# A change to a kernel

A Trainium2 kernel in raw Bass. Each change is traced through the code before it is run; then its result is given, and at the end why.

## The inputs

From the reference program:

~~~python
D_MODEL = 1024
BATCH = 1
SEQ = 1024
DEPTH = 1
ATTN_HEADS = 8
ATTN_HEAD_DIM = 64
ATTN_V_DIM = 2 * ATTN_HEAD_DIM
ATTN_WIDTH = ATTN_HEADS * 2 * ATTN_HEAD_DIM
Q_BLOCK = 128
CONV_WIDTH = 512
CONV_K = 3
POOL_WINDOWS = (2, 4, 8, 16)
POOL_GROUP = 128
POOL_WIDTH = POOL_GROUP * len(POOL_WINDOWS)
N_BRANCH = 3
D_FF = -(-8 * D_MODEL // (3 * 256)) * 256
EPS = 1e-6
OFF_Q = 0
OFF_K = OFF_Q + ATTN_WIDTH
OFF_V = OFF_K + ATTN_WIDTH
OFF_CB = OFF_V + ATTN_WIDTH
OFF_CC = OFF_CB + CONV_WIDTH
OFF_CH = OFF_CC + CONV_WIDTH
OFF_POOL = OFF_CH + CONV_WIDTH
OFF_GATE = OFF_POOL + POOL_WIDTH
IN_COLS = OFF_GATE + N_BRANCH * D_MODEL
kernel_name = "hybrid_diffattn_conv_pool_gated"
_drawn_inputs = setup_inputs
def setup_inputs(seed: int = 0) -> dict:
    key = jax.random.key(seed)
    ks = jax.random.split(key, 24)
    f32 = jnp.float32
    nrm = lambda k, shape, fan_in: jax.random.normal(k, shape, f32) * fan_in ** -0.5
    gain = lambda k, shape: 1.0 + 0.02 * jax.random.normal(k, shape, f32)
    L, D = DEPTH, D_MODEL
    return {
        "x": jax.random.normal(ks[0], (BATCH, SEQ, D), f32),
        "g_pre_mix": gain(ks[1], (L, D)),
        "w_in": nrm(ks[2], (L, D, IN_COLS), D),
        "b_gate": 0.02 * jax.random.normal(ks[3], (L, N_BRANCH * D), f32),
        "lambda_q1": 0.1 * jax.random.normal(ks[4], (L, ATTN_HEAD_DIM), f32),
        "lambda_k1": 0.1 * jax.random.normal(ks[5], (L, ATTN_HEAD_DIM), f32),
        "lambda_q2": 0.1 * jax.random.normal(ks[6], (L, ATTN_HEAD_DIM), f32),
        "lambda_k2": 0.1 * jax.random.normal(ks[7], (L, ATTN_HEAD_DIM), f32),
        "subln_g": gain(ks[8], (L, ATTN_V_DIM)),
        "w_attn_proj": nrm(ks[9], (L, ATTN_WIDTH, D), ATTN_WIDTH),
        "conv_w": nrm(ks[10], (L, CONV_K, CONV_WIDTH), CONV_K),
        "w_conv_proj": nrm(ks[11], (L, CONV_WIDTH, D), CONV_WIDTH),
        "pool_w": nrm(ks[12], (L, len(POOL_WINDOWS), POOL_GROUP, POOL_GROUP), POOL_GROUP),
        "pool_scale": 1.0 + 0.1 * jax.random.normal(ks[13], (L, POOL_WIDTH), f32),
        "w_pool_proj": nrm(ks[14], (L, POOL_WIDTH, D), POOL_WIDTH),
        "w_out": nrm(ks[15], (L, D, D), D),
        "g_post_mix": gain(ks[16], (L, D)),
        "g_pre_ffn": gain(ks[17], (L, D)),
        "w_gate_up": nrm(ks[18], (L, D, 2 * D_FF), D),
        "w_down": nrm(ks[19], (L, D_FF, D), D_FF),
        "g_post_ffn": gain(ks[20], (L, D)),
    }
def setup_inputs(seed=0):
    import zlib
    import numpy as np
    out = dict(_drawn_inputs(seed))
    spreads = {}
    factors = {'b_gate': 8.0,
     'lambda_k1': 4.161,
     'lambda_q2': 4.429,
     'subln_g': 6.254,
     'g_post_mix': 3.472,
     'g_pre_ffn': 3.462,
     'g_post_ffn': 18.538,
     'pool_scale': 2.692}
    for name, (base, spread) in spreads.items():
        noise = np.random.default_rng([zlib.crc32(name.encode()), seed]).standard_normal(out[name].shape)
        drawn = base * np.exp(spread * noise) if base else spread * noise
        out[name] = __import__('jax').numpy.asarray(drawn.astype(out[name].dtype))
    for name, factor in factors.items():
        out[name] = (out[name] * factor).astype(out[name].dtype)
    return out
~~~

## The kernel

This version passes the check below. Parts that the changes do not touch are left out, as marked.

~~~python
import math
from contextlib import ExitStack, contextmanager
import concourse.bass as bass
from concourse import mybir
F32 = mybir.dt.float32
F32R = mybir.dt.float32r
ALU = mybir.AluOpType
ACT = mybir.ActivationFunctionType
AX_X = mybir.AxisListType.X
P = 128
HALF = 512
EPS = 1e-6
MASKED = -1e30
WINDOWS = (2, 4, 8, 16)
HH, LL = 0, 1
PASSES = ((HH, HH), (HH, LL), (LL, HH))
class Count:
    def __init__(self):
        self.first, self.step, self.turn = 0, 0, 0
    def at(self, plus=0):
        v = self.first + plus
        return self.turn * self.step + v if self.step else v
# ... lines 23 to 28 left out
    def next(self, by=1):
        self.first += by
@contextmanager
def turns(eng, n, advance):
    before = {c: c.first for c in advance}
    with eng.Fori(0, n) as turn:
# ... lines 35 to 37 left out
        for c, step in advance.items():
            assert c.first - before[c] == step, (c.first - before[c], step)
            c.first, c.step, c.turn = before[c] + n * step, 0, 0
def wait_for(eng, sem, value):
    if not isinstance(value, int) or value > 0:
        eng.wait_ge(sem, value)
# ... lines 44 to 47 left out
def build(nc, x, g_pre_mix, w_in, b_gate, lambda_q1, lambda_k1, lambda_q2, lambda_k2, subln_g,
          w_attn_proj, conv_w, w_conv_proj, pool_w, pool_scale, w_pool_proj, w_out, g_post_mix,
          g_pre_ffn, w_gate_up, w_down, g_post_ffn, out):
    _, S, D = x.shape
    HD = lambda_q1.shape[1]
    HV = 2 * HD
    HEADS = w_attn_proj.shape[1] // HV
# ... lines 55 to 57 left out
    TT = S // P
# ... lines 59 to 62 left out
    assert S == D == 2 * HALF and KT == TT == HEADS == 8 and HV == P and CT == len(WINDOWS) == 4 and FC == 11
# ... lines 64 to 74 left out
    with ctx:
# ... lines 76 to 81 left out
        RF = R2 + 65536
# ... lines 83 to 85 left out
        RM = RT + 4096
        RC = RM + 4 * 4096 + 32
        consts_at = [RC]
        def at(name, shape, dt, offset):
            return nc.alloc_sbuf_tensor_at(name, shape, dt, offset=offset)
# ... lines 91 to 111 left out
        vh = at("vh", [P, 2, 2, TT, HV], F32R, R2 + 32768)
        pt = at("pt", [P, 2, 2, TT, P], F32R, R2 + 49152)
        ya = at("ya", [P, 2, HEADS, S], F32R, R2)
# ... lines 115 to 140 left out
        diff = at("diff", [P, 2, S], F32, RF + 16384)
        gates_raw = at("gates_raw", [P, 2, S], F32, R2 + 16384)
        y_row = at("y_row", [P, 2, HV], F32, RF + 28672)
        junk_o = at("junk_o", [P, HV], F32, RF + 28672 + 1024)
        u_lo = at("u_lo", [P, HV], F32, RF + 28672 + 1536)
        u_row = at("u_row", [P, 2, HV], F32, RF + 28672 + 2048)
# ... lines 147 to 160 left out
        y_out = at("y_out", [P, 2, 2, S], F32R, RM)
# ... lines 162 to 174 left out
        ident = const("ident", [P, P])
# ... lines 176 to 178 left out
        scale_p = const("scale_p", [P, CT])
        over_t = const("over_t", [P, 16])
        first_w = const("first_w", [P, 16])
        g_sub = const("g_sub", [P, HV])
        minus_half = const("minus_half", [P, 1])
        ssq = const("ssq", [P, 2, 4])
        rstd = const("rstd", [P, 2, 4])
        lam_in = const("lam_in", [P, 4, HD])
        lam_dot = const("lam_dot", [P, 2])
        lam_exp = const("lam_exp", [P, 2])
        neg_lam = const("neg_lam", [P, 1])
        neg_max = const("neg_max", [P, 2, 2])
        sums = const("sums", [P, 4, 2])
        rsums = const("rsums", [P, 4, 2])
        d_scale = const("d_scale", [P, 2])
        o_ssq = const("o_ssq", [P, 2])
        o_scale = const("o_scale", [P, 2])
        assert consts_at[0] <= 229344, consts_at[0]
# ... lines 197 to 202 stand in the diff
            return k_other[s][:, :]
        def proj_bank(first, part):
            return (U_BANK, PROJ_BANK)[part % 2] if first else PROJ_BANK
        v_dram = nc.dram_tensor("v_scratch", (2, S, D), F32).ap()
        y_dram = nc.dram_tensor("y_scratch", (HEADS, P, 2 * S), F32).ap()
        x1_dram = nc.dram_tensor("x1_scratch", (S, D), F32).ap()
        gate_dram = nc.dram_tensor("gate_scratch", (3 * D, S), F32).ap()
        conv_dram = nc.dram_tensor("conv_scratch", (CW, S), F32).ap()
        u_dram = nc.dram_tensor("u_scratch", (4 * P, S), F32).ap()
        h0_dram = nc.dram_tensor("h0_scratch", (2 * P, S), F32).ap()
        s_dram = nc.dram_tensor("s_scratch", (7, FC * P, HALF), F32).ap()
        raw_landed = [sem(f"raw_landed{i}") for i in range(2)]
        first_landed = [sem(f"first_landed{i}") for i in range(KT)]
        w_hi, w_lo = sem("w_hi"), sem("w_lo")
        groups_done = sem("groups_done")
        evacuated = [sem(f"evacuated{i}") for i in range(4)]
        tr_done = [sem(f"tr_done{i}") for i in range(2)]
        tr_free = [sem(f"tr_free{i}") for i in range(2)]
        tr_hi = sem("tr_hi")
# ... lines 222 to 237 left out
        u_lo_ready, u_ready = sem("u_lo_ready"), sem("u_ready")
# ... lines 239 to 286 left out
        BANKS = ((4, 5, 6), (7, 0, 1))
        T_AT = {"T3": 1, "B11": 2, "B21": 3, "T2": 4, "T4": 5, "T1": 6, "B22": 7}
        def after(first, name):
            if first:
                return {"P7": 1, "P1": 2, "P2": 3, "P6": 4, "P4": 5, "P5": 6}[name]
            return {"P7": 1, "P1": 2, "P3 before": 3, "P2": 4, "P6": 5, "P4": 6, "P5": 7}[name]
# ... lines 293 to 302 left out
        def made(q, name):
            if q == 0:
                return {"P7": 1, "P1": 2, "P2": 3, "P6": 4, "P4": 5, "P5": 6}[name]
            return 7 * q - 1 + {"P7": 1, "P1": 2, "P3 before": 3, "P2": 4, "P6": 5, "P4": 6, "P5": 7}[name]
        def third_made(q):
            return made(q + 1, "P3 before") if q + 1 < NQ else 7 * NQ
        def quads_of(kinds, q):
            return sum(kind in kinds for kind, _, _ in XQ[:q])
        def part_of(buf, c, half, pad=0):
            return buf[:, c, pad + HALF * half:pad + HALF * (half + 1)]
# ... lines 313 to 324 left out
        S_ROW = {name: j for j, (name, _) in enumerate(DOWN)}
        A_PART = {"A11": 0, "A12": 2, "A22": 3}
        def wd_piece(name, c):
            if name in ("B11", "T3"):
                return grid[:, LL, c, 1] if c < 4 else grid[:, HH, c - 4, 1] if c < 8 else grid[:, HH, c - 8, 0]
            if name in ("B21", "T4"):
                return grid[:, LL, c, 0] if c < 4 else grid[:, HH, c, 0] if c < 8 else grid[:, LL, c - 4, 0]
            if name in ("B12", "T1"):
                return grid[:, HH, 4 + c, 1] if c < 4 else grid[:, LL, c, 1] if c < 8 else rf_pieces[:, c - 6]
# ... lines 334 to 336 left out
        WD_GROUPS = {("B11", 0): (0, 4, grid[:, LL, 0:4, 1]), ("B11", 1): (4, 8, grid[:, HH, 0:4, 1]),
                     ("B11", 2): (8, 11, grid[:, HH, 0:3, 0]), ("B21", 0): (0, 4, grid[:, LL, 0:4, 0]),
                     ("B21", 1): (4, 8, grid[:, HH, 4:8, 0]), ("B21", 2): (8, 11, grid[:, LL, 4:7, 0]),
                     ("B12", 0): (0, 4, grid[:, HH, 4:8, 1]), ("B12", 1): (4, 8, grid[:, LL, 4:8, 1]),
# ... lines 341 to 354 left out
        def v_part(m):
            return slice(2 * (m % 4), 2 * (m % 4) + 2), slice(HALF * (m // 4), HALF * (m // 4) + HALF)
# ... lines 357 to 362 left out
        def _(sp):
            n = Count()
            def load(src, cols=P):
                slot = n.slot(2)
                wait_apart(sp, sp_passed, w_lo, n.at(-1))
                dst = raw[:, slot, :]
                if cols:
                    dst = dst.rearrange("p (k c) -> p k c", c=cols)[:, 0:src.shape[1], :]
                sp.dma_start(dst, src).then_inc(raw_landed[slot], 16)
# ... lines 372 to 386 left out
            with turns(sp, (HEADS - 2) // 2, {n: 4}) as it:
# ... lines 388 to 392 left out
            for q, (kind, col, _) in enumerate(XQ):
                if q < 2:
                    for b in range(2):
                        sp.wait_ge(v_landed[b], 32 * HEADS // 2)
                    sp.wait_ge(tr_free[0], TT + HEADS * TT)
                    sp.wait_ge(tr_free[1], TT + HEADS * (TT + TT // 2))
# ... lines 399 to 438 left out
            def load_wd(name, j):
                c0, c1, dst = WD_GROUPS[name, j]
                rows = w_down[0].rearrange("(c f p) d -> f p c d", f=2, p=P)[int(name[1]) - 1]
                cols = slice(HALF * (int(name[2]) - 1), HALF * int(name[2]))
                sp.dma_start(dst, rows[:, c0:c1, cols]).then_inc(wd_landed[name, j][0], 16)
            def load_s(g):
# ... lines 445 to 447 left out
                src = s_dram[S_ROW[name], P * c:P * (c + 1), :]
                if name in A_PART:
                    if c:
                        sp.wait_ge(hf_stored[A_PART[name]], 16 * c)
                    else:
                        sp.wait_ge(first_stored, 32)
                        f, half = int(name[2]) - 1, int(name[1]) - 1
                        src = h0_dram[P * f:P * (f + 1), HALF * half:HALF * (half + 1)]
# ... lines 456 to 459 left out
                sp.dma_start(s_piece(g), src).then_inc(d_landed[g % 6], 16)
# ... lines 461 to 499 left out
        def _(pool):
# ... lines 501 to 512 left out
            did(pool.memset(ident[:, :], 0.0))
            pool.affine_select(out=ident[:, :], in_=ident[:, :], compare_op=ALU.not_equal, fill=1.0,
# ... lines 515 to 546 left out
            def load_v(par, h):
                for a in range(2):
                    pool.dma_start(vh[:, par, a].bitcast(F32),
                                   v_dram[a].rearrange("(t p) c -> p t c", p=P)[:, :, bass.ds(h * HV, HV)])\
# ... lines 551 to 563 left out
            def norm(i):
# ... lines 565 to 567 left out
                did(pool.tensor_scalar(o_scale[:, b:b + 1], o_ssq[:, b:b + 1], 1.0 / HV, EPS, ALU.mult, ALU.add))
# ... lines 569 to 572 left out
            def store_y(par, h):
                pool.wait_ge(tr_free[1], heads_out.at(1) * (TT + TT // 2) + TT)
                pool.dma_start(y_dram[bass.ds(h, 1)].rearrange("a p c -> (a p) c"),
                               y_out[:, par].rearrange("p s t -> p (s t)").bitcast(F32)).then_inc(y_stored[par], 16)
# ... lines 577 to 591 left out
            with turns(pool, (HEADS - 2) // 2, {t: 16, step: 32, heads_in: 2, heads_out: 2}) as it:
                head(1, it * 2 + 1)
                head(0, it * 2 + 2)
            head(1, HEADS - 1, last=True)
            norm(6)
            norm(7)
            store_y(1, HEADS - 1)
# ... lines 599 to 613 left out
            for q, (kind, _, row0) in enumerate(XQ):
                dram = {"G": gate_dram, "U": u_dram, "B": conv_dram}.get(kind)
                if dram is None:
# ... lines 617 to 641 left out
            for h in range(HEADS):
# ... lines 643 to 660 left out
            for buf in (u_pad[:, :, 0:16], sum_a[:, 0:16], sum_b[:, 0:16]):
                pool.memset(buf, 0.0).then_inc(pads_ready, 1)
# ... lines 663 to 745 left out
                rstd_of(i % 2, 3)
        @block.scalar
        def _(act):
            n, r, g, p = Count(), Count(), Count(), Count()
            tr = [Count(), Count()]
            junk = ps[:, 6:8, :].rearrange("p a b -> p (a b)")
            def copy(dst, src, **kw):
                return act.activation(dst, src, ACT.Copy, **kw)
            def split(dst, elems=1024, cols=0, free=None):
                slot = n.slot(2)
                act.wait_ge(raw_landed[slot], n.rounds(2, 2 - KT) * 16)
                if free:
                    wait_for(act, *free)
                src = raw[:, slot, 0:elems]
                copy(dst, src.rearrange("p (k c) -> p k c", c=cols) if cols else src).then_inc(w_hi, 1)
                n.next()
            def split_ring(free):
                split(ring[:, r.slot(2), HH, :], free=free)
# ... lines 764 to 772 stand in the diff
                    act.wait_ge(x_first[i], 16)
                else:
                    act.wait_ge(x_landed[i % 2], 16 * (i // 2))
                wait_for(act, rstd_ready, i - 1)
                wait_for(act, squared, i)
                act.activation(junk, x_tile[:, i % 2, :], ACT.Square, accum_out=ssq[:, i % 2, 0:1])\
                    .then_inc(squared, 1)
            def x_hi(i):
                for b in range(2):
                    transposed_hi(b, xn[:, HH, 4 * b:4 * b + 4, P * i:P * (i + 1)])
            act.dma_start(x_tile[:, 0, :], x[0, 0:P, :]).then_inc(x_first[0], 16)
            act.dma_start(g_pre_mix_b[:, :], g_pre_mix[0, :].partition_broadcast(P)).then_inc(g1_landed, 16)
            square_x(0)
            for m in range(KT):
                k, c = v_part(m)
                act.wait_ge(first_landed[m], 16)
                copy(w_v[:, HH, k, c], first_tile(m).rearrange("p (k c) -> p k c", c=HALF)).then_inc(w_hi, 1)
                n.next()
# ... lines 791 to 794 left out
            for i in range(TT):
# ... lines 796 to 804 left out
                for half in range(2):
# ... lines 806 to 808 left out
                    copy(v_out[:, HH, half, :], ps[:, g.slot(4), :]).then_inc(v_high, 1)
                    g.next()
            t, heads_out = Count(), Count()
            def proj_hi_of(par, which, half, first=False):
                act.wait_ge(proj_done, p.at(1))
                copy((kt, qt)[which][:, par, HH, HALF * half:HALF * (half + 1)], ps[:, proj_bank(first, half), :],
                     scale=(1.0, HD ** -0.5)[which]).then_inc(proj_hi, 1)
                p.next()
            def raw_gates(which, half):
                act.wait_ge(proj_done, p.at(1))
                copy(gates_raw[:, which, HALF * half:HALF * (half + 1)], ps[:, PROJ_BANK, :]).then_inc(proj_lo, 1)
                p.next()
            def first_gates():
                act.wait_ge(diff_ready, HEADS * TT)
# ... lines 823 to 827 left out
            def sigmoid_half(dst, bias_col):
                wait_apart(act, act_passed, groups_done, g.at(1))
                act.activation(dst, ps[:, g.slot(4), :], ACT.Sigmoid, bias=bias_col)\
                    .then_inc(evacuated[g.slot(4)], 1)
                g.next()
            def sigmoid(dst, bias_col):
                for half in range(2):
                    sigmoid_half(dst(half), bias_col)
            def tokens(buf, m):
                return lambda half: buf[:, bass.ds(m, 1), HALF * half:HALF * (half + 1)]\
# ... lines 838 to 840 left out
                act.wait_ge(max_ready, t.at() * 2 + (c + 1))
                wait_for(act, diff_ready, t.at(-1))
                act.activation(e_t[:, i % 2, c, 0:w],
                               ps[:, 2 * c:2 * c + 2, :].rearrange("p a b -> p (a b)")[:, 0:w], ACT.Exp,
                               bias=neg_max[:, i % 2, c:c + 1], accum_out=sums[:, i % 4, c:c + 1])\
                    .then_inc(exp_done, 1)
            def take_u_lo(i):
                act.wait_ge(pv_done, t.at(-1))
                wait_for(act, u_ready, t.at(-2))
                copy(u_lo[:, :], ps[:, U_BANK, HV:2 * HV]).then_inc(u_lo_ready, 1)
            def square_o(i):
                act.wait_ge(u_ready, t.at(-1))
                wait_for(act, o_scaled, t.at(-3))
                wait_for(act, o_squared, t.at(-2))
                act.activation(junk_o[:, :], u_row[:, i % 2, :], ACT.Square,
                               scale=rsums[:, i % 4, 0:1], accum_out=o_ssq[:, i % 2:i % 2 + 1])\
                    .then_inc(o_squared, 1)
            def y_hi(par, i):
# ... lines 859 to 866 stand in the diff
                    for b in range(before // 4 + 1):
                        blocks = min(4, before + 1 - 4 * b)
                        transposed_hi(b, pt[:, before % 2, HH, 4 * b:4 * b + blocks, :], blocks)
                if not lag:
                    exps(i, 0)
                    exps(i, 1)
                if lag == 1:
                    split_ring((proj_done, p.at()))
                    first_gates()
                if not lag:
                    if i == 1:
                        split_weights(1, par)
                    if i == 2 and not last:
                        split_weights(0, par)
                    if i == 6 and last:
                        split_ring((proj_done, p.at()))
                    if i % 2 == 1:
                        if last:
                            raw_gates(i // 4, i // 2 % 2)
                        else:
# ... lines 887 to 894 stand in the diff
            def split_weights(which, par):
                split(proj_weights(which, par, HH), free=(proj_done, p.at()))
                r.next()
            for half in range(2):
                proj_hi_of(0, 0, half, first=True)
            for b in range(4):
                act.wait_ge(v_stored[b], 16 * TT)
            split_weights(0, 1)
            for half in range(2):
                proj_hi_of(0, 1, half, first=True)
            for i in range(TT):
                step_of(0, i, first=True)
            with turns(act, (HEADS - 2) // 2, {n: 4, r: 4, p: 8, t: 16, tr[0]: 16, tr[1]: 24, heads_out: 2}):
                for par in (1, 0):
                    for i in range(TT):
                        step_of(par, i)
            for i in range(TT):
                step_of(1, i, last=True)
            def gates_half(m, half):
                sigmoid_half(merged[:, m, HALF * half:HALF * (half + 1)], bias_g[:, m:m + 1])
            step_of(0, 0, lag=1)
            gates_half(2, 0)
            step_of(0, 1, lag=2)
            gates_half(2, 1)
            split_next()
            step_of(0, 2, lag=3)
            gates_half(3, 0)
            step_of(0, 3, lag=4)
            gates_half(3, 1)
            pr, sums_n = Count(), Count()
            def x_hi_of(name, q, summed=False):
                if summed:
                    act.wait_ge(xt_summed, sums_n.at(1))
                    sums_n.next()
                    src = x_raw[name][:, :, :]
                else:
                    src = corner(x_pair[q % 2], name)
                copy(x_op[name][:, HH], src).then_inc(xt_hi, 1)
            def x_s_hi(kept):
                copy(s_op[kept][:, HH], s_raw[kept][:, LL]).then_inc(xs_hi, 1)
            def x_copy(dst, bank):
                copy(dst[:, :], ps[:, bank, :]).then_inc(x_copied, 1)
# ... lines 937 to 940 left out
            def direct_part(q):
# ... lines 942 to 950 left out
                part, src = part_of(stage, 1, 0), ps[:, BANKS[q % 2][0], :]
                if kind == "G":
                    done = act.activation(part, src, ACT.Sigmoid, bias=bias_g[:, row0 // P + 1:row0 // P + 2])
                else:
                    done = copy(part, src)
                done.then_inc(direct_act, 1)
            def x_quad(q):
# ... lines 958 to 967 left out
                if q:
                    act.wait_ge(x_products, made(q, "P3 before"))
# ... lines 970 to 1000 left out
            act.wait_ge(y_stored[0], 16 * HEADS // 2)
# ... lines 1002 to 1030 left out
            def pool_out(c):
                for half in range(2):
                    act.wait_ge(groups_done, g.at(1))
                    copy(yp[:, HH, c, HALF * half:HALF * (half + 1)], ps[:, g.slot(4), :],
                         scale=scale_p[:, c:c + 1]).then_inc(yp_hi, 1)
                    g.next()
            for m in range(KT):
# ... lines 1038 to 1040 left out
                if m < 4:
                    act.wait_ge(d_ready, 2 * m + 2)
                    copy(yp[:, HH, m, :], d_raw[:, :]).then_inc(d_hi, 1)
# ... lines 1044 to 1054 left out
            def merged_hi(i, newer=0):
                wait_apart(act, act_passed, groups_done, g.at(-newer))
                copy(ring[:, r.slot(2), HH, :].rearrange("p (k t) -> p k t", t=P),
# ... lines 1058 to 1083 left out
            with turns(act, (TT - 2) // 2, {r: 2, g: 4, tile: 2, tr[0]: 2, tr[1]: 2}) as it:
# ... lines 1085 to 1096 left out
            def t_hi_of(name, b, summed=False):
                if summed:
                    act.wait_ge(t_summed, sums_n.at(1))
                    sums_n.next()
                    src = t_raw[name][:, :, :]
                else:
                    src = corner(pair[b], name)
                copy(t_op[name][:, HH], src).then_inc(t_hi, 1)
            def bank_copy(dst, bank):
                copy(dst[:, :], ps[:, bank, :]).then_inc(copied, 1)
            def silu_of(c, half, src=None):
                part = gated_part(c, half)
                return act.activation(part, part if src is None else src, ACT.Silu)
            def ff_quad(kind, first=False, last=False):
# ... lines 1111 to 1119 left out
                if not first:
                    act.wait_ge(products_done, pr.at(after(first, "P3 before")))
# ... lines 1122 to 1154 left out
            def op_hi_of(g):
# ... lines 1156 to 1159 left out
                copy(d_op[:, g % 4, 0, :], s_piece(g)).then_inc(op_hi, 1)
# ... lines 1161 to 1164 left out
                copy(d_op[:, g % 4, 2, :], wd_piece(t_name, c)).then_inc(op_hi, 1)
            def down_copy(product, tile0, col):
                for i in range(4):
                    act.wait_ge(down_done, 4 * FC * product + 4 * (FC - 1) + i + 1)
                    copy(ff_sum[:, tile0 + i, HALF * col:HALF * (col + 1)], ps[:, DOWN_BANKS[product][i], :])\
# ... lines 1170 to 1175 left out
            def s_hi_of(kept):
                copy(s_op[kept][:, HH], s_raw[kept][:, LL]).then_inc(s_hi, 1)
# ... lines 1178 to 1232 left out
        @block.vector
        def _(dve):
            n, r, g, p = Count(), Count(), Count(), Count()
            tr = [Count(), Count()]
            trs, step = Count(), Count()
            def did(ins):
                ins.then_inc(dve_step, 1)
                step.next()
                dve.wait_ge(dve_step, step.at())
            def lo(dst, src, hi):
                return dve.tensor_tensor(dst, src, hi.bitcast(F32), ALU.subtract)
            def split(buf, elems=1024, cols=0):
                slot = n.slot(2)
                dve.wait_ge(w_hi, n.at(1))
                src = raw[:, slot, 0:elems]
                lo(buf(LL), src.rearrange("p (k c) -> p k c", c=cols) if cols else src, buf(HH)).then_inc(w_lo, 1)
                n.next()
            def split_next():
# ... lines 1251 to 1260 stand in the diff
                wait_for(dve, tr_done[1], i - 1)
                dve.scalar_tensor_tensor(xs_tile[:, i % 2, :], x_tile[:, i % 2, :], rstd[:, i % 2, 0:1],
                                         g_pre_mix_b[:, :], ALU.mult, ALU.mult).then_inc(rows_ready, 1)
            def x_lo(i):
                for b in range(2):
                    transposed_lo(b, lambda s: xn[:, s, 4 * b:4 * b + 4, P * i:P * (i + 1)])
            for m in range(KT):
                k, c = v_part(m)
                dve.wait_ge(w_hi, n.at(1))
                lo(w_v[:, LL, k, c], first_tile(m).rearrange("p (k c) -> p k c", c=HALF), w_v[:, HH, k, c])\
                    .then_inc(w_lo, 1)
                n.next()
                if m == 0:
                    dve.wait_ge(g1_landed, 16)
                    x_rows(0)
                if m == 2:
                    x_lo(0)
                if m == 4:
                    x_rows(1)
            for i in range(TT):
# ... lines 1281 to 1298 left out
                for half in range(2):
# ... lines 1300 to 1302 left out
                    lo(v_out[:, LL, half, :], ps[:, g.slot(4), :], v_out[:, HH, half, :])\
# ... lines 1304 to 1306 left out
            def proj_lo_of(par, which, half, first=False):
                dve.wait_ge(proj_hi, p.at(1))
                buf, s = (kt, qt)[which], slice(HALF * half, HALF * (half + 1))
                dve.scalar_tensor_tensor(buf[:, par, LL, s], ps[:, proj_bank(first, half), :], (1.0, HD ** -0.5)[which],
                                         buf[:, par, HH, s].bitcast(F32), ALU.mult, ALU.subtract)\
                    .then_inc(proj_lo, 1)
                p.next()
            def difference(i):
# ... lines 1315 to 1317 left out
                did(dve.tensor_scalar(d_scale[:, b:b + 1], sums[:, s, 0:1], rsums[:, s, 1:2], neg_lam[:, :],
                                      ALU.mult, ALU.mult))
                dve.scalar_tensor_tensor(diff[:, b, 0:w], e_t[:, b, 1, 0:w], d_scale[:, b:b + 1],
                                         e_t[:, b, 0, 0:w], ALU.mult, ALU.add).then_inc(diff_ready, 1)
            def masked(i):
                dve.wait_ge(scores_done, t.at(1))
                block = ps[:, i // 4:i // 4 + 3:2, P * (i % 4):P * (i % 4 + 1)]
                did(dve.tensor_tensor(block, block, mask[:, :, :], ALU.add))
            def maximum(i, c):
                dve.tensor_reduce(neg_max[:, i % 2, c:c + 1],
                                  ps[:, 2 * c:2 * c + 2, :].rearrange("p a b -> p (a b)")[:, 0:P * (i + 1)],
                                  AX_X, ALU.max, negate=True).then_inc(max_ready, 1)
            def y_of(i):
                dve.wait_ge(o_scaled, t.at(-2))
                dve.scalar_tensor_tensor(y_row[:, i % 2, :], u_row[:, i % 2, :],
                                         o_scale[:, i % 2:i % 2 + 1], g_sub[:, :], ALU.mult, ALU.mult)\
                    .then_inc(y_ready, 1)
            def sum_u(i):
# ... lines 1336 to 1342 stand in the diff
                    maximum(i, 0)
# ... lines 1344 to 1349 stand in the diff
                        blocks = min(4, before + 1 - 4 * b)
                        transposed_lo(b, lambda s: pt[:, before % 2, s, 4 * b:4 * b + blocks, :], blocks)
                if not lag:
                    difference(i)
                if lag == 1:
                    split_next()
                if not lag:
                    if i == 1:
                        split_weights(1, par)
                    if i == 2 and not last:
                        split_weights(0, par)
                    if i == 6 and last:
                        split_next()
                    if i % 2 == 1 and not last:
# ... lines 1364 to 1371 stand in the diff
                r.next()
            for half in range(2):
                proj_lo_of(0, 0, half, first=True)
            for b in range(4):
                dve.wait_ge(v_stored[b], 16 * TT)
            split_weights(0, 1)
            for half in range(2):
                proj_lo_of(0, 1, half, first=True)
            dve.wait_ge(mask_ready, 2)
            for b in range(4):
                dve.wait_ge(v_stored[b], 16 * TT)
            for i in range(TT):
                step_of(0, i, first=True)
            with turns(dve, (HEADS - 2) // 2, {n: 4, r: 4, p: 8, t: 16, trs: 40, step: 48}):
                for par in (1, 0):
                    for i in range(TT):
                        step_of(par, i)
            for i in range(TT):
                step_of(1, i, last=True)
            def whole(dst, a, kh, half):
                s = slice(HALF * half, HALF * (half + 1))
                did(dve.tensor_tensor(dst, a[:, HH, 4 * kh:4 * kh + 4, s].bitcast(F32),
                                      a[:, LL, 4 * kh:4 * kh + 4, s].bitcast(F32), ALU.add))
            def x_s_sum(kept, in0, in1, op):
                dve.tensor_tensor(s_raw[kept][:, LL], in0, in1, op).then_inc(xs_summed, 1)
            step_of(0, 0, lag=1)
            whole(s_raw[2][:, LL], xn, 0, 0)
            whole(s_raw[3][:, HH], xn, 0, 1)
            step_of(0, 1, lag=2)
            split_next()
            x_s_sum(3, s_raw[2][:, LL], s_raw[3][:, HH], ALU.subtract)
            whole(s_raw[1][:, HH], xn, 1, 1)
            step_of(0, 2, lag=3)
            dve.wait_ge(pv_done, HEADS * TT)
            x_s_sum(1, s_raw[3][:, HH], s_raw[1][:, HH], ALU.add)
            step_of(0, 3, lag=4)
# ... lines 1408 to 1419 left out
            def x_lo_of(name, q):
                dve.wait_ge(xt_hi, t_n.at(1))
                src = x_raw[name][:, :, :] if name in x_raw else corner(x_pair[q % 2], name)
                lo(x_op[name][:, LL], src, x_op[name][:, HH]).then_inc(xt_lo, 1)
                t_n.next()
            def x_s_lo(kept, n_hi):
                dve.wait_ge(xs_hi, n_hi)
                lo(s_op[kept][:, LL], s_raw[kept][:, LL], s_op[kept][:, HH]).then_inc(xs_lo, 1)
# ... lines 1428 to 1497 left out
            x_s_sum(2, s_raw[1][:, LL], s_raw[2][:, LL], ALU.subtract)
# ... lines 1499 to 1501 left out
            dve.wait_ge(y_stored[1], 16 * HEADS // 2)
# ... lines 1503 to 1509 left out
            x_s_sum(4, s_raw[4][:, HH], s_raw[2][:, LL], ALU.subtract)
# ... lines 1511 to 1532 left out
            def pool_d(c):
                w = WINDOWS[c]
                src, k = u_pad[:, c, :], 1
                dve.wait_ge(u_landed, 16 * 4)
                dve.wait_ge(pads_ready, 4)
                for dst in (sum_a, sum_b, sum_a, sum_b)[:c + 1]:
                    did(dve.tensor_tensor(dst[:, 16:16 + S], src[:, 16:16 + S], src[:, 16 - k:16 + S - k], ALU.add))
                    src, k = dst, 2 * k
                assert k == w
                wait_for(dve, d_hi, c)
                did(dve.tensor_tensor(first_w[:, 0:w], src[:, 16:16 + w], over_t[:, 0:w], ALU.mult))
                dve.scalar_tensor_tensor(d_raw[:, w:S], src[:, 16 + w:16 + S], 1.0 / w, u_pad[:, c, 16 + w:16 + S],
# ... lines 1545 to 1547 left out
            def pool_out(c):
                for half in range(2):
                    dve.wait_ge(yp_hi, 2 * c + half + 1)
                    s = slice(HALF * half, HALF * (half + 1))
                    dve.scalar_tensor_tensor(yp[:, LL, c, s], ps[:, g.slot(4), :], scale_p[:, c:c + 1],
# ... lines 1553 to 1558 left out
            for m in range(KT):
# ... lines 1560 to 1567 left out
                for half in range(2):
                    dve.wait_ge(groups_done, g.at(1))
                    s = slice(HALF * half, HALF * (half + 1))
# ... lines 1571 to 1573 left out
                if m < 4:
                    dve.wait_ge(d_hi, m + 1)
                    lo(yp[:, LL, m, :], d_raw[:, :], yp[:, HH, m, :]).then_inc(d_lo, 1)
                if 2 <= m < 6:
                    pool_out(m - 2)
            def merged_lo(i):
                slot = r.slot(2)
                dve.wait_ge(m_hi, r.at(1 - m_first))
                lo(ring[:, slot, LL, :].rearrange("p (k t) -> p k t", t=P), merged[:, :, bass.ds(i * P, P)],
                   ring[:, slot, HH, :].rearrange("p (k t) -> p k t", t=P)).then_inc(m_lo, 1)
                r.next()
            for j in range(KT):
# ... lines 1586 to 1588 left out
                for turn, (m1, half) in enumerate(order):
# ... lines 1590 to 1594 left out
                    m, s = 2 * (j % 4) + m1, slice(HALF * half, HALF * (half + 1))
# ... lines 1596 to 1608 left out
            def residual(b, i, first=False, last=False):
                if not last:
                    merged_lo(i + 1)
                if not first:
                    dve.wait_ge(tr_done[1], tile.at(tr_first))
                dve.wait_ge(rstd_ready, tile.at() * 2 + (TT + 1))
                for half in range(2):
                    s = slice(HALF * half, HALF * (half + 1))
# ... lines 1617 to 1632 left out
            tr_first = TT + HEADS * (TT + TT // 2)
# ... lines 1634 to 1641 left out
            whole(s_raw[2][:, LL], hn, 0, 0)
            hn_lo(TT - 1)
            def hidden(half, newer):
                wait_evacuated(dve, g, -newer)
                dve.wait_ge(groups_done, g.at(1))
                s = slice(HALF * half, HALF * (half + 1))
# ... lines 1648 to 1661 left out
            def t_lo_of(name, b):
                dve.wait_ge(t_hi, t_n.at(1))
                src = t_raw[name][:, :, :] if name in t_raw else corner(pair[b], name)
                lo(t_op[name][:, LL], src, t_op[name][:, HH]).then_inc(t_lo, 1)
# ... lines 1666 to 1697 left out
            def ff_quad(kind, first=False, last=False):
# ... lines 1699 to 1706 left out
                if kind == 0 and not first:
                    last_up(pr.at(after(first, "P3 before")))
# ... lines 1709 to 1739 left out
            def op_lo_of(g):
                (s_name, t_name), c = DOWN[g // FC], g % FC
                dve.wait_ge(op_hi, 2 * g + 1)
                lo(d_op[:, g % 4, 1, :], s_piece(g), d_op[:, g % 4, 0, :]).then_inc(op_lo, 1)
                dve.wait_ge(op_hi, 2 * g + 2)
                lo(d_op[:, g % 4, 3, :], wd_piece(t_name, c), d_op[:, g % 4, 2, :]).then_inc(op_lo, 1)
# ... lines 1746 to 1752 left out
            def s_lo_of(kept, n_hi):
                dve.wait_ge(s_hi, n_hi)
                lo(s_op[kept][:, LL], s_raw[kept][:, LL], s_op[kept][:, HH]).then_inc(s_lo, 1)
            def s_sum(kept, in0, in1, op):
                dve.tensor_tensor(s_raw[kept][:, LL], in0, in1, op).then_inc(s_summed, 1)
            g.next()
            dve.wait_ge(tr_free[0], TT + HEADS * TT + TT)
            dve.wait_ge(tr_free[1], TT + HEADS * (TT + TT // 2) + TT)
            whole(s_raw[3][:, HH], hn, 0, 1)
            s_sum(3, s_raw[2][:, LL], s_raw[3][:, HH], ALU.subtract)
# ... lines 1763 to 1767 left out
            s_sum(2, s_raw[1][:, LL], s_raw[2][:, LL], ALU.subtract)
# ... lines 1769 to 1783 left out
            s_sum(4, s_raw[4][:, HH], s_raw[2][:, LL], ALU.subtract)
# ... lines 1785 to 1860 left out
            finish(TT - 1)
        @block.tensor
        def _(pe):
            n, r, g, p = Count(), Count(), Count(), Count()
            tr = [Count(), Count()]
            def job_weights():
                pe.wait_ge(w_lo, n.at(1))
                n.next()
            def group(operands, weights=None, midway=None):
                bank = g.slot(4)
                if g.first >= 4:
                    wait_evacuated(pe, g, -4)
                pairs = list(operands)
                for i, (lhs, rhs) in enumerate(pairs):
                    if midway and i == len(pairs) // 2:
                        midway()
                    if weights is not None and i % (2 * len(PASSES)) == 0:
                        pe.wait_ge(w_lo, weights + i // (2 * len(PASSES)) + 1)
# ... lines 1879 to 1886 stand in the diff
                tr[b].next()
            def job(moving, cols=P, blocks=KT, order=None):
                job_weights()
                slot = r.slot(2)
                w = ring[:, slot].rearrange("p s (k c) -> p s k c", c=cols)
                for m, half in order or [(m, half) for m in range(cols // P) for half in range(2)]:
                    group((w[:, a, k, P * m:P * (m + 1)], moving[:, b, k, HALF * half:HALF * (half + 1)])
                          for k in range(blocks) for a, b in PASSES)
                r.next()
            def half_job(moving, half):
                if half == 0:
                    job_weights()
                slot = r.slot(2)
                group((ring[:, slot, a, P * k:P * (k + 1)], moving[:, b, k, HALF * half:HALF * (half + 1)])
                      for k in range(KT) for a, b in PASSES)
                if half == 1:
                    r.next()
            def x_transposed(i):
# ... lines 1905 to 1909 left out
            for i in range(TT):
                if 0 < i < TT - 1:
                    x_transposed(i + 1)
                for b in range(2):
                    pe.wait_ge(tr_free[b], i + 1)
# ... lines 1915 to 1927 left out
                    wait_for(pe, proj_lo, p.at(-1 if first else 0))
                for k in ks:
                    for a, b in PASSES:
                        last = pe.matmul(ps[:, proj_bank(first, half), :], proj_weights(which, par, a)[:, P * k:P * (k + 1)],
                                         xn[:, b, k, HALF * half:HALF * (half + 1)],
                                         start=(k == 0 and (a, b) == PASSES[0]),
                                         stop=(k == KT - 1 and (a, b) == PASSES[-1]))
                if part % 2 == 1:
                    last.then_inc(proj_done, 1)
                    p.next()
            def scores(par, i):
                wait_for(pe, exp_done, t.at() * 2)
                for chunk in range(i // 4 + 1):
                    w = min(HALF, P * (i + 1) - HALF * chunk)
                    for n_pass, (a, b) in enumerate(PASSES):
                        for c in range(2):
                            rows = slice(HD * c, HD * (c + 1))
                            last = pe.matmul(ps[:, 2 * c + chunk, 0:w], qt[rows, par, a, P * i:P * (i + 1)],
# ... lines 1946 to 1956 stand in the diff
                    heads_v.next()
                for b in range(i // 4 + 1):
                    pe.wait_ge(tr_free[b], tr[b].at(-newer[b]))
                wait_for(pe, u_ready, t.at(-2))
                for k in range(i + 1):
                    pe.matmul(ps[:, U_BANK, 0:2 * HV], pt[:, i % 2, HH, k, :], vh[:, par, :, k, :],
                              start=k == 0, stop=k == i, skip_group_check=True)
                    last = pe.matmul(ps[:, U_BANK, 0:HV], pt[:, i % 2, LL, k, :], vh[:, par, HH, k, :],
                                     start=False, stop=k == i, skip_group_check=True)
# ... lines 1966 to 1972 stand in the diff
                        pe.wait_ge(proj_lo, p.at(-1))
# ... lines 1974 to 1983 stand in the diff
                    half_job(xn, 0)
                if not lag:
# ... lines 1986 to 1993 stand in the diff
                    proj_part(which, part, 0, first=True)
            for b in range(4):
                wait_evacuated(pe, g, b - 4)
            for i in range(TT):
                step_of(0, i, first=True)
            with turns(pe, (HEADS - 2) // 2, {n: 4, p: 8, t: 16, tr[0]: 16, tr[1]: 24, heads_v: 2}):
                for par in (1, 0):
                    for i in range(TT):
                        step_of(par, i)
            for i in range(TT):
                step_of(1, i)
            r.next(2 * HEADS + 2)
            step_of(0, 0, lag=1)
            step_of(0, 1, lag=2)
            half_job(xn, 1)
            step_of(0, 2, lag=3)
            half_job(xn, 0)
            step_of(0, 3, lag=4)
# ... lines 2012 to 2016 left out
            def x_product(bank, name, block, opens=False):
                for k in range(4):
                    for a, b in PASSES:
                        last = pe.matmul(ps[:, bank, :], x_op[name][:, a, k, :], block(b, k),
                                         start=opens and (k, a, b) == (0, HH, HH),
                                         stop=(k, a, b) == (3, LL, HH), skip_group_check=True)
# ... lines 2023 to 2054 left out
            for b in range(2):
                pe.wait_ge(tr_free[b], tr[b].at())
# ... lines 2057 to 2072 left out
            pe.wait_ge(y_landed, 16 * HEADS)
# ... lines 2074 to 2100 left out
            with turns(pe, (TT - 2) // 2, {r: 2, g: 4, tile: 2, tr[0]: 2, tr[1]: 2}):
# ... lines 2102 to 2114 left out
            for b in range(2):
                pe.wait_ge(tr_free[b], tr[b].at())
# ... lines 2117 to 2126 left out
            def product(bank, name, block, opens=False):
                for k in range(4):
                    for a, b in PASSES:
                        last = pe.matmul(ps[:, bank, :], t_op[name][:, a, k, :], block(b, k),
                                         start=opens and (k, a, b) == (0, HH, HH),
                                         stop=(k, a, b) == (3, LL, HH), skip_group_check=True)
# ... lines 2133 to 2137 left out
            def ff_quad(kind, first=False):
# ... lines 2139 to 2147 left out
                if not first:
                    if first is None:
# ... lines 2150 to 2225 left out
~~~

## The check

Each version is built for the chip and then run in the instruction-level simulator with its race detector on. The run must end, and the outputs must be finite and agree with the reference within bounds. A version can fail by a data race, a semaphore race, a deadlock, NaN or inf, wrong values, a read of memory that it has not written, or a refusal by the build. The simulator fills memory that was never written with NaN and refuses most reads of bytes that still belong to an earlier tile. The race detector takes semaphore waits and drains, with what follows from them, as order. Queue order serves between TensorE's matmuls and transposes, except in the row-tile case below; on another engine it does not order a compute instruction's write after an earlier compute instruction's read, whatever the distance. It also counts as data races, when nothing orders them, two engines on one PSUM bank and 32-partition quadrant, reads included; two matmuls from different row tiles of one tiling mode into one bank and quadrant; and two Pool instructions in which different Q7 cores both read or both write the same 16 partitions, the cores being counted from each operand's start partition. A wait on an engine's compute instruction covers its earlier compute instructions. Most reads of SBUF or PSUM bytes last written under another tensor's name are refused, padding included.

## Change 1, to the kernel above

~~~diff
--- before.py
+++ after.py
@@ -197,6 +197,7 @@
         ps = ctx.enter_context(nc.psum_tensor("ps", [P, 8, 512], F32))
         TB = (4, 5)
         U_BANK, PROJ_BANK = 6, 7
+        Y_COLS = slice(2 * HV, 3 * HV)
         def proj_weights(which, par, s):
             if which or not par:
                 return ring[:, which, s, :]
@@ -764,9 +765,11 @@
                 r.next()
             def split_next():
                 split_ring((groups_done, g.at()))
-            def transposed_hi(b, dst, blocks=4):
+            def transposed_hi(b, dst, blocks=4, src=None):
                 wait_apart(act, act_passed, tr_done[b], tr[b].at(1))
-                copy(dst, ps[:, TB[b], 0:P * blocks].rearrange("p (k t) -> p k t", t=P)).then_inc(tr_hi, 1)
+                if src is None:
+                    src = ps[:, TB[b], 0:P * blocks]
+                copy(dst, src.rearrange("p (k t) -> p k t", t=P)).then_inc(tr_hi, 1)
                 tr[b].next()
             def square_x(i):
                 if i < 2:
@@ -859,8 +862,11 @@
                 if i == 0:
                     heads_out.next()
                     act.wait_ge(y_free, heads_out.at())
-                transposed_hi(1, y_out[:, par, HH, P * i:P * (i + 1)].rearrange("p (k t) -> p k t", t=P), 1)
+                transposed_hi(1, y_out[:, par, HH, P * i:P * (i + 1)].rearrange("p (k t) -> p k t", t=P), 1,
+                              ps[:, U_BANK, Y_COLS])
             def step_of(par, i, lag=0, first=False, last=False):
+                if not (first and i < 4):
+                    y_hi(par if i >= 4 else 1 - par, (i - 4) % TT)
                 if lag < 2 and not (first and i < 1):
                     wait_for(act, pv_done, t.at(-2))
                     before = (i - 1) % TT
@@ -887,8 +893,6 @@
                             proj_hi_of(1 - par, i // 4, i // 2 % 2)
                 if lag < 3 and not (first and i < 2):
                     take_u_lo((i - 2) % TT)
-                if not (first and i < 4):
-                    y_hi(par if i >= 4 else 1 - par, (i - 4) % TT)
                 if lag < 3 and not (first and i < 2):
                     square_o((i - 2) % TT)
                 t.next()
@@ -1251,10 +1255,11 @@
                 slot = r.slot(2)
                 split(lambda s: ring[:, slot, s, :])
                 r.next()
-            def transposed_lo(b, buf, blocks=4):
+            def transposed_lo(b, buf, blocks=4, src=None):
                 dve.wait_ge(tr_hi, trs.at(1))
-                lo(buf(LL), ps[:, TB[b], 0:P * blocks].rearrange("p (k t) -> p k t", t=P), buf(HH))\
-                    .then_inc(tr_free[b], 1)
+                if src is None:
+                    src = ps[:, TB[b], 0:P * blocks]
+                lo(buf(LL), src.rearrange("p (k t) -> p k t", t=P), buf(HH)).then_inc(tr_free[b], 1)
                 trs.next()
             def x_rows(i):
                 dve.wait_ge(rstd_ready, i + 1)
@@ -1336,7 +1341,8 @@
                 dve.wait_ge(u_lo_ready, t.at(-1))
                 dve.tensor_tensor(u_row[:, i % 2, :], ps[:, U_BANK, 0:HV], u_lo[:, :], ALU.add).then_inc(u_ready, 1)
             def y_lo(par, i):
-                transposed_lo(1, lambda s: y_out[:, par, s, P * i:P * (i + 1)].rearrange("p (k t) -> p k t", t=P), 1)
+                transposed_lo(1, lambda s: y_out[:, par, s, P * i:P * (i + 1)].rearrange("p (k t) -> p k t", t=P), 1,
+                              ps[:, U_BANK, Y_COLS])
             def step_of(par, i, lag=0, first=False, last=False):
                 if not lag:
                     masked(i)
@@ -1344,6 +1350,8 @@
                     maximum(i, 1)
                 if lag < 4 and not (first and i < 3):
                     y_of((i - 3) % TT)
+                if not (first and i < 4):
+                    y_lo(par if i >= 4 else 1 - par, (i - 4) % TT)
                 if lag < 2 and not (first and i < 1):
                     before = (i - 1) % TT
                     for b in range(before // 4 + 1):
@@ -1364,8 +1372,6 @@
                         proj_lo_of(1 - par, i // 4, i // 2 % 2)
                 if lag < 3 and not (first and i < 2):
                     sum_u((i - 2) % TT)
-                if not (first and i < 4):
-                    y_lo(par if i >= 4 else 1 - par, (i - 4) % TT)
                 t.next()
             def split_weights(which, par):
                 split(lambda s: proj_weights(which, par, s))
@@ -1879,8 +1885,8 @@
                     last = pe.matmul(ps[:, bank, :], lhs, rhs, start=i == 0, stop=i == len(pairs) - 1)
                 last.then_inc(groups_done, 1)
                 g.next()
-            def transpose_rows(b, src, blocks=4):
-                wait_for(pe, tr_free[b], tr[b].at())
+            def transpose_rows(b, src, blocks=4, elsewhere=0):
+                wait_for(pe, tr_free[b], tr[b].at(-elsewhere))
                 for k in range(blocks):
                     last = pe.transpose(ps[:, TB[b], P * k:P * (k + 1)], src[:, P * k:P * (k + 1)], ident[:, :])
                 last.then_inc(tr_done[b], 1)
@@ -1946,11 +1952,11 @@
                                              kt[rows, par, b, HALF * chunk:HALF * chunk + w],
                                              start=n_pass == 0, stop=n_pass == 2)
                 last.then_inc(scores_done, 1)
-            def diff_transposed(i):
+            def diff_transposed(i, y_rows):
                 pe.wait_ge(diff_ready, t.at())
                 for b in range(i // 4 + 1):
                     blocks = min(4, i + 1 - 4 * b)
-                    transpose_rows(b, diff[:, i % 2, HALF * b:HALF * b + P * blocks], blocks)
+                    transpose_rows(b, diff[:, i % 2, HALF * b:HALF * b + P * blocks], blocks, (0, y_rows)[b])
             def weighted_values(par, i, newer):
                 if i == 0:
                     pe.wait_ge(v_landed[par], heads_v.rounds(2, 2) * 32)
@@ -1966,7 +1972,9 @@
                 last.then_inc(pv_done, 1)
             def y_transposed(i):
                 pe.wait_ge(y_ready, t.at(-3))
-                transpose_rows(1, y_row[:, i % 2, :], 1)
+                wait_for(pe, u_ready, t.at(-2))
+                pe.transpose(ps[:, U_BANK, Y_COLS], y_row[:, i % 2, :], ident[:, :]).then_inc(tr_done[1], 1)
+                tr[1].next()
             def step_of(par, i, lag=0, first=False, last=False):
                 if not lag:
                     if i == 0:
@@ -1974,10 +1982,12 @@
                     if i == 4:
                         pe.wait_ge(proj_lo, p.at(-2))
                     scores(par, i)
+                if lag < 5 and not (first and i < 4):
+                    y_transposed((i - 4) % TT)
                 newer = (0, 0)
                 if lag < 2 and not (first and i < 1):
                     before = (i - 1) % TT
-                    diff_transposed(before)
+                    diff_transposed(before, int(lag < 5 and not (first and i < 4)))
                     newer = (1, before // 4)
                 if lag == 1:
                     pe.wait_ge(exp_done, 2 * HEADS * TT)
@@ -1986,8 +1996,6 @@
                     proj_part(i // 4, i % 4, 1 - par)
                 if lag < 3 and not (first and i < 2):
                     weighted_values(par if i >= 2 else 1 - par, (i - 2) % TT, newer)
-                if lag < 5 and not (first and i < 4):
-                    y_transposed((i - 4) % TT)
                 t.next()
             for which in range(2):
                 for part in range(4):
~~~

### Trace

1. Diff hunks in order.
   - `Y_COLS` is columns 256:384 of a PSUM bank.
   - ACT `transposed_hi` gains `src`. Its default is still TB bank 4 or 5.
   - ACT `y_hi` reads bank 6 at `Y_COLS`, still gated by `tr_done[1]`, and moves to the top of `step_of`.
   - DVE `transposed_lo` gains `src`. `y_lo` reads bank 6 and moves after `y_of`, before the diff residue.
   - PE `transpose_rows` gains `elsewhere`, which lowers the `tr_free[b]` wait.
   - `diff_transposed` gains `y_rows`, used for b = 1.
   - `y_transposed` waits for `u_ready`, writes bank 6 and increments `tr_done[1]`.
   - PE `step_of` puts `y_transposed` after `scores`, ahead of `diff_transposed` and `weighted_values`.

2. Operands. `ps[:, U_BANK, Y_COLS]` is 128 fp32 columns, bytes 1024 to 1536 of one 2 KiB bank. A PE transpose into PSUM and ACT and DVE reads of it are legal. The product uses columns 0:256, so no bytes overlap. `src.rearrange("p (k t) -> p k t", t=P)` gives [P, 1, 128], matching the destination.

3. Do the counts still pair up? With t as the global step number, PE issues y(t-4) and then diff(t-1). ACT runs `y_hi` and then `transposed_hi(b, ...)`; DVE runs `y_lo` and then `transposed_lo`. The shared `tr_hi` count is therefore met in one order on both sides. At t = 5, PE has tr[1] = 1 from y(0); then y(1) makes 2 and diff(4) for b = 1 makes 3. ACT waits for 2 in `y_hi` and 3 for b = 1. These agree. Per head, tr[1] still gains 8 y blocks and 4 diff blocks, that is 12. `store_y` waits for `heads_out.at(1) * 12 + 8`, whose total is unchanged when y(7) is taken at the next head's step 3.

4. Can the new order deadlock? At t = 4, PE `scores` needs `exp_done` 8 from steps 0 to 3. `y_transposed` needs `y_ready` 1, made by DVE `y_of(0)` in step 3, and `u_ready` 2, made by `sum_u(1)` in step 3. That sum needs `take_u_lo(1)`, which needs `pv_done` 3-1 = 2, issued by PE in step 3. All belong to the previous step. ACT's leading `y_hi` in step 4 needs `scores(4)` and that transpose to have been passed, and `y_free` 1, which Pool gives before its first head. No cycle appears in these lines.

5. Is bank 6 free when y is transposed into it? PE waits for `wait_for(pe, u_ready, t.at(-2))`, so the last `sum_u` read is complete. `sum_u` waits for `u_lo_ready`, so the ACT read of bank 6 is complete too. The write at entry is ordered against both readers.

6. Does the lowered wait for b = 1 protect bank 5? At t = 5, y(1) has been issued, so tr[1] = 2, and `transpose_rows(1, ..., elsewhere=1)` waits for `tr_free[1]` 1. Bank 5's earlier readers are finished, because only the y block in bank 6 is excluded. At t = 6, tr[1] is 4 after y(2), and the wait is for 3, which covers diff(4). Bank 5 closes. The relaxed wait, however, no longer says that the new y block has been read.

7. Is bank 6 free again when `weighted_values` writes it in the same step? Its waits are `u_ready` at t-2, which was already reached before y was transposed, and:
   `for b in range(i // 4 + 1): pe.wait_ge(tr_free[b], tr[b].at(-newer[b]))`
   Here i is the product row, (step-2) mod 8. For the steps within a head:
   - Step 6: row 4, so b = 1 is visited. newer[1] = 5//4 = 1, and only diff(5) is newer than the y block. The wait covers `y_lo`, and through `tr_hi` it covers `y_hi`.
   - Step 7 and the next head's step 0: same, newer[1] = 1.
   - Step 1: row 7, newer[1] = 0, so every block is covered.
   - Steps 2 to 5: rows 0 to 3, `range(1)`, so `tr_free[1]` is never waited on here.

8. First trip of the uncovered case: par 0, i = 4, t = 4. PE transposes y(0) into bank 6, making `tr_done[1]` one higher. ACT `y_hi` then reads bank 6 and increments `tr_hi`; DVE `y_lo` reads it and increments `tr_free[1]`. Meanwhile PE goes on to `diff_transposed(3)`, with b = 0 only, and later `weighted_values(0, 2, (1, 0))`, whose first matmul writes `ps[:, U_BANK, 0:2 * HV]`.

9. Does another wait on PE carry the order indirectly?
   - `diff_ready` at t.at() = 4 is DVE's `difference(3)` in step 3, before `y_lo(0)` of step 4.
   - The b = 0 `tr_free[0]` wait in `transpose_rows` reaches diff(2), handled by DVE in step 3.
   - In `weighted_values`, `tr_free[0]` at tr[0] - 1 is again diff(2). Although `y_lo` comes before `transposed_lo` of diff(3) on DVE, diff(3) is exactly the block excluded by newer[0] = 1.
   - The visible `proj_lo` waits count only `p` groups already issued. The newest at step 4 was evacuated in step 3. Part of `proj_part` is left out, but its group for step 5 has not been issued, so no `proj_lo` from step 4 exists.
   - `split_weights` on DVE occurs at i = 1 and 2, earlier than step 4, so `w_lo` cannot carry it.
   - The `v_landed` wait applies only to row 0.
   No path leads from ACT's or DVE's bank 6 read back to PE before the product.

10. Do disjoint columns save it? The Trainium skill's PSUM page states that collisions go by bank and 32-partition quadrant, not address, reads included. The product matmul writes all four quadrants of bank 6 while the ACT Copy or DVE subtract reads columns 256:384 of them. PE order separates the transpose from the product but says nothing about readers. The same gap recurs at i = 5, and in later heads at i = 2, 3, 4 and 5.

11. Could values go wrong first? The product's start clears `has_written` bits of bank 6 but not data, and nothing accumulates onto the y block. In simulation the transposed values remain. The y block's next overwrite is step t+1, behind `u_ready` t-1, whose `sum_u` follows `y_lo` on DVE; that wait also orders the data overwrite. The remaining fault is the bank conflict alone.

12. Forecast: counts, operands, bank 5 and liveness close. The unordered pair is the PE product of row 2 into bank 6 against ACT `y_hi` and DVE `y_lo` of row 0, first met at step 4 of the first head. The order is missing on every schedule, so the race detector should report a PSUM bank race.

Verdict before the run: it fails with a data race (chance of passing: 4 in 100).

### Result

The version failed with a data race.

~~~text
PsumBankConflict: PSUM bank conflict (core 0): Activation READ(ps) and the earlier PE WRITE(ps) both use PSUM bank 6, partitions 0-31, and nothing orders them: the earlier instruction is PE instruction #661 and engine Activation is only synchronized with PE instructions through #641.
Prior Instruction I-8182 :  PE Matmult out=[dt.float32@ps_set+3072:[[4096, 128], [1, 128]]] in=[dt.float32r@vh_70_set+128:[[4096, 128], [1, 128]], dt.float32r@pt_71_set+1152:[[4096, 128], [1, 128]]] start_tensor_calc=False stop_tensor_calc=False tile_size=(128, 128) tile_position=(0, 0) 
Current Instruction I-1917 : ACT Activation wait:S[tr_done1]>=9 out=[dt.float32r@y_out_132_set:[[4096, 128], [1, 128]]] in=[dt.float32@ps_set+3328:[[4096, 128], [1, 128]], 0, 1, 0] func=ActivationFunctionType.Copy  update:S[tr_hi]++1
~~~

## Trying a fix

Steps 7 to 10 found this: `tr_done1` 9 is eight x blocks plus y(0); PE #661 writes bank 6 from column 0, ACT reads 3328, column 256. Every product must wait for `tr_free[1]`. Separately, the lag 4 `y_transposed` asks `u_ready` for 65, yet `sum_u` makes 64.

~~~diff
--- before.py
+++ after.py
@@ -1962,5 +1962,5 @@
                     pe.wait_ge(v_landed[par], heads_v.rounds(2, 2) * 32)
                     heads_v.next()
-                for b in range(i // 4 + 1):
+                for b in range(2):
                     pe.wait_ge(tr_free[b], tr[b].at(-newer[b]))
                 wait_for(pe, u_ready, t.at(-2))
@@ -1971,7 +1971,8 @@
                                      start=False, stop=k == i, skip_group_check=True)
                 last.then_inc(pv_done, 1)
-            def y_transposed(i):
+            def y_transposed(i, lag):
                 pe.wait_ge(y_ready, t.at(-3))
-                wait_for(pe, u_ready, t.at(-2))
+                if lag < 4:
+                    wait_for(pe, u_ready, t.at(-2))
                 pe.transpose(ps[:, U_BANK, Y_COLS], y_row[:, i % 2, :], ident[:, :]).then_inc(tr_done[1], 1)
                 tr[1].next()
@@ -1984,5 +1985,5 @@
                     scores(par, i)
                 if lag < 5 and not (first and i < 4):
-                    y_transposed((i - 4) % TT)
+                    y_transposed((i - 4) % TT, lag)
                 newer = (0, 0)
                 if lag < 2 and not (first and i < 1):
~~~

`newer[1]` excludes only this step's diff block, so each product now follows `y_lo` and, through `tr_hi`, `y_hi`. Neither needs that product, so no cycle appears. At t = 66 PE still waits for `u_ready` 64; at t = 67 the skipped wait has nothing left to cover, and `y_lo` of t = 66 touches the same bank only by reading, before `y_transposed` rewrites it: `y_ready` 64 precedes that `y_lo`. That last pair is the main risk. Chance of passing: 50 in 100.

The patched version failed with a data race.

~~~text
PsumBankConflict: PSUM bank conflict (core 0): PE WRITE(ps) and the earlier Activation READ(ps) both use PSUM bank 6, partitions 0-31, and nothing orders them: the earlier instruction is Activation instruction #527 and engine PE is only synchronized with Activation instructions through #526. Two engines may not access one 2048-byte PSUM bank within the same 32-partition quadrant at the same time, reads included and whether or not their bytes overlap (here partitions 0-127 on Activation and 0-127 on PE): the bank is one single-ported RAM per partition and the hardware does not arbitrate. On trn2 the NEFF runs to completion and NRT reports TRAINIUM_NC_ERROR_TYPE_PSUM_COLLISION (NRT_EXEC_COMPLETED_WITH_ERR, code 1004), a colliding read can return corrupted data and a colliding Activation or DVE write is mostly dropped; measured for every pairing of a PE write, an Activation read or write and a DVE read or write in one block, clean across quadrants and across banks. Order the two with a semaphore wait, or put them on different banks. (neuron-cc's scheduler fences such pairs, in a pass co
~~~

### A second try, on top of the first

The first message is gone; the first patch fell short at the tail. PE WRITE meets Activation READ #527 on bank 6, with PE synchronized only through #526. The cut message shows no row, so the place is recounted. Where `u_ready` t-2 is waited for, `sum_u` of step t-1 follows that step's `y_lo`, which follows `y_hi`, so all three readers are covered. At t = 67 (lag 4) the first patch skips that wait, since `sum_u` stops at 64. `y_ready` 64 is made before `y_lo` of t = 66, and no product comes between. So `y_transposed` of y(63) can write while `y_hi` of y(62) reads, likely #527. The repair must wait for the newest y block instead: `tr_free[1]` at `tr[1].at()`, made by that `y_lo`.

~~~diff
--- before.py
+++ after.py
@@ -1975,4 +1975,6 @@
                 if lag < 4:
                     wait_for(pe, u_ready, t.at(-2))
+                else:
+                    pe.wait_ge(tr_free[1], tr[1].at())
                 pe.transpose(ps[:, U_BANK, Y_COLS], y_row[:, i % 2, :], ident[:, :]).then_inc(tr_done[1], 1)
                 tr[1].next()
~~~

At lag 4 `tr[1]` stands at 8 + 64 + 32 - 1 = 103, and `y_lo` of t = 66 makes exactly that. It needs only the transpose PE issued at lag 3 and `y_hi`, so no cycle appears. The last `y_lo` makes 104, the count SP awaits before the first quads. What remains open is the left-out first write of bank 6 after lag 4; the printed `tr_free` waits before it likely cover its readers. Chance of passing: 85 in 100.

The patched version passed the check.

The pass confirms the patches together: they cure the fault. By the printed lines, each added wait orders a write of bank 6 behind y readers that no other wait covered; the pass itself does not show that. Given up is the overlap of a product or the last y transpose with the readers of an earlier y block. The first try's "has nothing left to cover" is false: `y_hi` and `y_lo` of t = 66 remained. Its "before `y_transposed` rewrites it" is false too: nothing gave that order once the wait was skipped. The second forecast rested on left-out lines: the first write of bank 6 after lag 4, and so its place among the printed waits, is not shown. The patched version was not run on a chip.

## Why change 1 failed

The Trainium skill's PSUM page settles the rule: collisions go by bank and quadrant, disjoint columns included, and give status 1004 and mostly wrong read data. A chip would be harmed if the accesses overlap in time.

Before the change, y went to bank 5 through `transpose_rows(1, ...)`, whose full `tr_free[1]` wait also held the next transpose into that bank. The product in bank 6 had no y reader to wait for, so `range(i // 4 + 1)` was enough.

A second fault lay in the drain. A wait may ask only for a count that its producer will make. `t.at(-2)` outruns `sum_u` at lag 4. Up to lag 3 that wait also carries the order behind the previous step's y readers, because `sum_u` follows `y_lo` on DVE. Once `sum_u` has stopped, the wait cannot be met as written, and when capped or skipped it does not give that order. The second message names a PE write of bank 6 beside an ACT read but shows no row. That the place is lag 4 is inferred from the recount, and borne out by the pass of the second patch, which adds a wait only there. A wait on `tr_free[1]` names those readers directly.

The trace in hindsight. The forecast was right. Step 7 decided it, with step 8's row 2 confirmed by the message. Step 9 rested partly on the left-out body of `proj_part`; the message confirms that nothing there orders the pair.

Steps 3 and 6: "tr[1] = 1", "2", "3", "`tr_free[1]` 1" omit the base TT = 8; true values are 9, 10, 11 and 9. For t = 6 in step 6, "4" and "3" are likewise 12 and 11.

Step 12: that counts and liveness close is false. At lag 4 the wait asks for a `u_ready` that the printed `sum_u` calls never make: likely a hang, which no run showed, since the first patch already skipped that wait.

Step 11: "that wait also orders the data overwrite" fails at lag 4, since lag 3 has no `sum_u`; "The remaining fault is the bank conflict alone" falls with it. The second run bore this out once the wait was skipped. The patched version has neither fault.

To carry over. When a block moves into a PSUM bank that another product writes, recheck each wait before that product for every row, and recount the waits in the drain steps, where their producers have already stopped. Before dropping such a wait, list every reader that it ordered, not only the one it names.
